# A change to a kernel

A Trainium2 kernel in Tile. Each change is traced through the code before it is run; then its result is given, and at the end why.

## The inputs

From the reference program:

~~~python
D_MODEL = 1024
BATCH = 1
SEQ = 256
DEPTH = 2
CHUNK = 64
D_MIX = D_MODEL
POOL_WINDOWS = (2, 4, 8, 16)
N_POOL_GROUPS = len(POOL_WINDOWS)
D_POOL = D_MIX // 4
POOL_GC = D_POOL // N_POOL_GROUPS
D_SGU = D_MIX // 2
SGU_HEADS = 4
SGU_HD = D_SGU // SGU_HEADS
SGU_BLOCK = 128
D_CONV = D_MIX - D_POOL - D_SGU
CONV_W = 3
D_IN = D_POOL + 2 * D_SGU + 3 * D_CONV
SPLITS = (D_POOL, D_POOL + D_SGU, D_POOL + 2 * D_SGU, D_POOL + 2 * D_SGU + D_CONV, D_POOL + 2 * D_SGU + 2 * D_CONV)
D_FF = (7 * D_MODEL) // 2
N_EXPERTS = 8
TOP_K = 2
N_DENSE = (DEPTH + 1) // 2
N_MOE = DEPTH // 2
EPS = 1e-6
kernel_name = "hybrid_pool_sgu_shortconv_moe"
_drawn_inputs = setup_inputs
def setup_inputs(seed: int = 0) -> dict:
    key = jax.random.key(seed)
    ks = jax.random.split(key, 24)
    def nrm(k, shape, scale):
        return jax.random.normal(k, shape, jnp.float32) * scale
    return {
        "x": nrm(ks[0], (BATCH, SEQ, D_MODEL), 1.0),
        "norm1_g": 1.0 + nrm(ks[1], (DEPTH, D_MODEL), 0.05),
        "w_in": nrm(ks[2], (DEPTH, D_MODEL, D_IN), D_MODEL ** -0.5),
        "pool_w": nrm(ks[3], (DEPTH, N_POOL_GROUPS, POOL_GC, POOL_GC), POOL_GC ** -0.5),
        "pool_scale": 1.0 + nrm(ks[4], (DEPTH, D_POOL), 0.1),
        "sgu_ln_g": 1.0 + nrm(ks[5], (DEPTH, D_SGU), 0.05),
        "sgu_ln_b": nrm(ks[6], (DEPTH, D_SGU), 0.02),
        "sgu_w": nrm(ks[7], (DEPTH, SGU_HEADS, SGU_BLOCK, SGU_BLOCK), SGU_BLOCK ** -0.5),
        "sgu_b": 1.0 + nrm(ks[8], (DEPTH, SGU_HEADS, SGU_BLOCK), 0.05),
        "conv_w": nrm(ks[9], (DEPTH, CONV_W, D_CONV), CONV_W ** -0.5),
        "group_g": 1.0 + nrm(ks[10], (DEPTH, D_MIX), 0.05),
        "w_out": nrm(ks[11], (DEPTH, D_MIX, D_MODEL), D_MIX ** -0.5),
        "norm2_g": 1.0 + nrm(ks[12], (DEPTH, D_MODEL), 0.05),
        "ffn_w_gate": nrm(ks[13], (N_DENSE, D_MODEL, D_FF), D_MODEL ** -0.5),
        "ffn_w_up": nrm(ks[14], (N_DENSE, D_MODEL, D_FF), D_MODEL ** -0.5),
        "ffn_w_down": nrm(ks[15], (N_DENSE, D_FF, D_MODEL), D_FF ** -0.5),
        "router_w": nrm(ks[16], (N_MOE, D_MODEL, N_EXPERTS), D_MODEL ** -0.5),
        "router_b": nrm(ks[17], (N_MOE, N_EXPERTS), 0.01),
        "moe_w_gate": nrm(ks[18], (N_MOE, N_EXPERTS, D_MODEL, D_FF), D_MODEL ** -0.5),
        "moe_w_up": nrm(ks[19], (N_MOE, N_EXPERTS, D_MODEL, D_FF), D_MODEL ** -0.5),
        "moe_w_down": nrm(ks[20], (N_MOE, N_EXPERTS, D_FF, D_MODEL), D_FF ** -0.5),
        "final_g": 1.0 + nrm(ks[21], (D_MODEL,), 0.05),
    }
def setup_inputs(seed=0):
    import zlib
    import numpy as np
    out = dict(_drawn_inputs(seed))
    spreads = {}
    factors = {'sgu_ln_b': 3.386, 'router_b': 4.577}
    for name, (base, spread) in spreads.items():
        noise = np.random.default_rng([zlib.crc32(name.encode()), seed]).standard_normal(out[name].shape)
        drawn = base * np.exp(spread * noise) if base else spread * noise
        out[name] = __import__('jax').numpy.asarray(drawn.astype(out[name].dtype))
    for name, factor in factors.items():
        out[name] = (out[name] * factor).astype(out[name].dtype)
    return out
~~~

## The kernel

This version passes the check below. Parts that the changes do not touch are left out, as marked.

~~~python
from contextlib import ExitStack
import concourse.bass as bass
import concourse.tile as tile
from concourse import mybir
from concourse._compat import with_exitstack
F32 = mybir.dt.float32
F32R = mybir.dt.float32r
BF16 = mybir.dt.bfloat16
I32 = mybir.dt.int32
AF = mybir.ActivationFunctionType
ALU = mybir.AluOpType
AX = mybir.AxisListType
PSUM = bass.MemoryType.PSUM
P = 128
D = 1024
T = 256
NB = T // P
KD = D // P
FF = 3584
NPAN = FF // 512
NE = 8
EPS = 1e-6
PAD = 16
OFF = 1000.0
NEG = -3.0e38
C_PS, C_CW, C_GA, C_GC, C_SB, C_RW = 0, 4, 16, 20, 24, 32
# ... lines 27 to 33 stand in the diff
                 w_in, w_out, w_gate, w_up, w_down, m_gate, m_up, m_down, out):
    nc = tc.nc
    NRAW, NWC, NWH = 7, 5, 8
    cst = ctx.enter_context(tc.tile_pool(name="cst", bufs=1))
    wp = ctx.enter_context(tc.tile_pool(name="wp", bufs=2))
    sb = ctx.enter_context(tc.tile_pool(name="sb", bufs=2))
    mxs = ExitStack()
    mx = mxs.enter_context(tc.tile_pool(name="mx", bufs=1))
    ps = ctx.enter_context(tc.tile_pool(name="ps", bufs=4, space=PSUM))
    def bank(tag, name):
        return ps.tile([P, 512], F32, tag=tag, name=name)
# ... lines 45 to 48 left out
    def panel_steps(n_exp):
        steps = []
        if n_exp == 1:
            flat = [(0, n) for n in range(NPAN)]
        else:
            flat = [(2 * p + j, n) for p in range(n_exp // 2) for n in range(NPAN) for j in range(2)]
        for i, (e, n) in enumerate(flat):
            last = i == len(flat) - 1
            steps.append(("G", e, n))
            if n_exp == 1 and not last and i > 0:
                steps.append(("D",) + flat[i - 1])
            steps.append(("U", e, n))
# ... lines 61 to 65 left out
    def add_ffn(steps, g, u, d):
        for kind, e, n in steps:
            src = {"G": g, "U": u, "D": d}[kind]
# ... lines 69 to 73 left out
    moe0 = 2 * len(order)
    add_ffn(moe_steps, m_gate, m_up, m_down)
    NW = len(order)
    extra = []
    HALF = (0, 2 * NW - 1)
    raws, conv, pos, slots = {}, {}, [0, 0, 0], {}
# ... lines 80 to 87 left out
    def w_dma(j, between=None):
        while pos[0] < min(j, NW):
            i = pos[0]
            tag, bufs = raw_tag(i)
# ... lines 92 to 98 left out
            for j2 in range(parts):
                q = slice(j2 * 2048 // parts, (j2 + 1) * 2048 // parts)
                nc.sync.dma_start(t[:, q], order[i][:, q])
                if between and j2 == 0:
# ... lines 103 to 105 left out
    def w_conv(j, eng=None):
        while pos[1] < min(j, 2 * NW):
            i = pos[1]
            w_dma(i // 2 + 1)
            r = raws[i // 2][:, (i % 2) * 1024:(i % 2 + 1) * 1024]
            h = wp.tile([P, 1024], F32R, tag="wh", name=f"wh{i}", bufs=NWH)
            lo = wp.tile([P, 1024], F32R, tag="wl", name=f"wl{i}", bufs=NWC)
            for q in [slice(0, 512), slice(512, 1024)] if i in HALF else [slice(0, 1024)]:
                nc.scalar.copy(h[:, q], r[:, q])
            e = eng or nc.vector
            cut = 704 if i >= 2 * NW - 4 else 1024
            e.tensor_tensor(lo[:, :cut], r[:, :cut], h[:, :cut].bitcast(F32), op=ALU.subtract)
            if cut < 1024:
                nc.gpsimd.tensor_tensor(lo[:, cut:], r[:, cut:], h[:, cut:].bitcast(F32), op=ALU.subtract)
            conv[i] = (h, lo)
            pos[1] += 1
            if i % 2:
                del raws[i // 2], r
    def piece(k, hold=False):
        i = pos[2]
        pos[2] += 1
        w_dma(NW)
# ... lines 128 to 134 stand in the diff
        first = pos[2]
        w_conv(first + NWC)
        return [piece(k, True) for _ in range(n)]
    def release(chain, n=NWC):
        with ExitStack() as st:
            for ins in chain:
                st.enter_context(tc.issue_after(ins.ins))
            w_conv(min(pos[2] + NWC, pos[1] + n))
    def mm3(o, xh, xl, wh, wl, start, stop):
        nc.tensor.matmul(o, xh, wh, start=start, stop=False)
        nc.tensor.matmul(o, xl, wh, start=False, stop=False)
        nc.tensor.matmul(o, xh, wl, start=False, stop=stop)
    xs = cst.tile([P, NB, D], F32, name="xs")
    con = cst.tile([P, N_CON], F32, name="con")
    par = cst.tile([P, C_WS], F32, name="par")
    rcnt = mx.tile([P, 2, T], F32, name="rcnt")
    wsT = mx.tile([P, 2, 4, P], F32, name="wsT")
    nc.sync.dma_start(xs[:, 0, :512], x[:P, :512])
    nc.scalar.dma_start(con[:, :P], consts[:, :P])
    nc.scalar.dma_start(par, params[:, :C_WS])
    w_dma(1, lambda: nc.sync.dma_start(xs[:, 0, 512:], x[:P, 512:]))
    nc.sync.dma_start(xs[:, 1], x[P:])
# ... lines 157 to 159 left out
    nc.sync.dma_start(con[:, P:], consts[:, P:K_RC])
    nc.sync.dma_start(rcnt, consts[:, K_RC:].rearrange("p (c t) -> p c t", c=2))
    def load_rows(l, eng):
        lnr = mx.tile([P, D], F32, tag="lnr", name=f"lnr{l}")
        eng.dma_start(lnr, rows[l].partition_broadcast(P))
        gbr = mx.tile([P, 512], F32, tag="gbr", name=f"gbr{l}")
        eng.dma_start(gbr, rows_s[l].partition_broadcast(P))
        return lnr, gbr
# ... lines 168 to 174 stand in the diff
    mhalf = cst.tile([P, 2], F32, name="mhalf")
    nc.vector.memset(mhalf, -0.5)
    nc.scalar.copy(mhalf[:, 1:2], mhalf[:, 0:1])
    ones_b = cst.tile([P, P], BF16, name="ones_b")
    nc.vector.memset(ones_b, 1.0)
    tri_b = cst.tile([P, P], BF16, name="tri_b")
    rwg = cst.tile([P, KD, NE], F32, name="rwg")
    def load_rest():
        nc.vector.tensor_copy(tri_b, con[:, K_TRI:K_TRI + P])
        nc.gpsimd.memset(wsT[64:, :, :, :64], 0.0)
        nc.vector.tensor_tensor(scg, par[:, C_PS:C_PS + 4], par[:, C_GA:C_GA + 4], op=ALU.mult)
        nc.vector.tensor_tensor(rwg, par[:, C_RW:C_RW + 64].rearrange("p (k e) -> p k e", k=KD),
                                par[:, C_N2 + 8:C_N2 + 16].unsqueeze(2).to_broadcast([P, KD, NE]), op=ALU.mult)
# ... lines 188 to 193 left out
    rb_t = cst.tile([P, NE], F32, name="rb_t")
    nc.gpsimd.dma_start(rb_t, rb.partition_broadcast(P))
    scg = cst.tile([P, 4], F32, name="scg")
    apad = mx.tile([P, 2, PAD + T], F32, name="apad")
    nc.gpsimd.memset(apad[:, :, :PAD], 0.0)
    s_t = mx.tile([P, 2, PAD + T], F32, name="s_t")
    nc.gpsimd.memset(s_t[:, :, :PAD], 0.0)
    t_t = mx.tile([P, 2, PAD + T], F32, name="t_t")
    nc.gpsimd.memset(t_t[:, :, :PAD], 0.0)
# ... lines 203 to 209 stand in the diff
        return (r, i) if ins else r
    last_junk = []
    def stats(b, nm, ins=False):
        junk = t2(f"junk{nm}{b}", BF16)
        last_junk[:] = [junk]
        ss = [col(f"ss{nm}{b}{i}") for i in range(2)]
        for i in range(2):
            q = slice(i * 512, (i + 1) * 512)
            nc.scalar.activation(junk, xs[:, b, q], AF.Square, scale=1.0 / 32.0, accum_out=ss[i])
        tot = col(f"tot{nm}{b}")
        nc.vector.scalar_tensor_tensor(tot, ss[0], EPS, ss[1], op0=ALU.add, op1=ALU.add)
        if ins:
            return (tot, *rstd_of(tot, f"rs{nm}{b}", True))
        return tot, rstd_of(tot, f"rs{nm}{b}")
    def transpose4(src, i, nm, tag="mm"):
        pt = bank(tag, f"tr{nm}")
        for c in range(4):
            nc.tensor.transpose(pt[:, c * P:(c + 1) * P], src[:, (i * 4 + c) * P:(i * 4 + c + 1) * P], ident)
        return pt
    def split(hi, lo, pt):
        return (nc.scalar.copy(hi, pt),
                nc.vector.tensor_tensor(lo, pt, hi.bitcast(F32), op=ALU.subtract))
    def big(name, dt=F32R):
        return sb.tile([P, KD, T], dt, tag="big", name=name, bufs=4)
    def scaled_T(b, nm, c0, hT, lT):
        pts = [transpose4(xs[:, b], i, f"{nm}{b}{i}").rearrange("p (c t) -> p c t", c=4) for i in range(2)]
# ... lines 236 to 245 left out
    def token_products(acc, hT, lT, groups, between=None):
        k0 = 0
        for gi, n in enumerate(groups):
            ws = group(2, n) if n > 1 else [piece(2)]
            for b in range(NB):
                tk = slice(b * P, (b + 1) * P)
                for j in range(2 * n):
                    kk = k0 + j
                    wh, wl = ws[j // 2]
# ... lines 255 to 258 left out
    def channel_products(acc, hT, lT):
        for c in range(2):
            wh, wl = piece(8)
# ... lines 262 to 277 left out
    def mixer(l, hT, lT, tots, rss, after):
        def token_panel(nm, tag):
            acc = [bank(tag, f"{nm}{l}{b}") for b in range(NB)]
            token_products(acc, hT, lT, (3, 1) if nm == "v" else (1, 1, 1, 1))
            return acc
        def channel_panel(nm, tag="mm"):
# ... lines 284 to 307 left out
        us = []
# ... lines 309 to 369 left out
        py = bank("dn", f"py{l}").rearrange("p (c t) -> p c t", c=2)
# ... lines 371 to 400 left out
        def project(acc, b, k, w, first, last):
            wh, wl = w
# ... lines 403 to 425 left out
        if l == 1:
            mxs.close()
            extra[:] = [ctx.enter_context(tc.tile_pool(name="wx", bufs=1)), pos[0]]
# ... lines 429 to 444 left out
    def dense_ffn(hT, lT, rss, after):
        gact, hTs, acc = {}, {}, {}
# ... lines 447 to 449 left out
        for kind, e, n in dense_steps:
            last = n == NPAN - 1
            if kind == "G" and n == 0:
                pp = [bank("mm", f"G0{b}") for b in range(NB)]
                token_products(pp, hT, lT, (3, 1))
                gs = []
                for b in range(NB):
                    gt = t2(f"sg0{b}")
# ... lines 458 to 460 left out
            elif kind == "G":
                for i in range(2):
                    pp = channel_products(bank("mm", f"G{n}{i}"), hT, lT)
                    gt = t2(f"sg{n}{i}")
# ... lines 465 to 467 left out
            elif kind == "U":
                for i in range(2):
                    pp = channel_products(bank("mm", f"U{n}{i}"), hT, lT)
                    if n == 0:
# ... lines 472 to 476 left out
                        gt = t2(f"sgT{i}")
                        nc.vector.tensor_tensor(v(gt), v(pt), rB, op=ALU.mult)
                    else:
                        gt = gact.pop((n, i))
                        nc.gpsimd.tensor_tensor(v(gt), v(gt), rB, op=ALU.mult)
                    nc.vector.tensor_tensor(gt, gt, pp, op=ALU.mult)
                    hh, hl = t2(f"hh{n}{i}", F32R), t2(f"hl{n}{i}", F32R)
                    split(hh, hl, gt)
                    hTs[n, i] = (v(hh), v(hl))
            else:
                if n == 0:
                    for b in range(NB):
                        for i in range(2):
                            acc[b, i] = bank("dn", f"dn{b}{i}")
                k0 = 0
                for g in (1, 3) if last else (1, 1, 1, 1):
                    ws = group(1, g) if g > 1 else [piece(1)]
                    for b in range(NB):
                        tk = slice(b * P, (b + 1) * P)
                        for j, (wh, wl) in enumerate(ws):
                            hh, hl = hTs[n, (k0 + j) // 2]
                            c = (k0 + j) % 2
                            for i in range(2):
                                q = slice(i * 512, (i + 1) * 512)
                                mm3(acc[b, i], hh[:, c, tk], hl[:, c, tk], wh[:, 0, q], wl[:, 0, q],
                                    n == 0 and k0 + j == 0, last and k0 + j == 3)
                        if last and k0 > 0:
                            with tc.high_priority():
                                for i in range(2):
                                    q = slice(i * 512, (i + 1) * 512)
                                    nc.vector.tensor_tensor(xs[:, b, q], acc[b, i], xs[:, b, q], op=ALU.add)
                            release(after(b))
                    k0 += g
    posm = cst.tile([P, NB, NE, 2], F32, name="posm")
# ... lines 511 to 517 stand in the diff
    rank = cst.tile([P, NB, NE], F32, name="rank")
    selb = cst.tile([P, NB, NE], BF16, name="selb")
    rsx = cst.tile([P, NB, 2], F32R, name="rsx")
    last_pow = []
    def route_block(b, xh, xl):
        pts = [transpose4(xs[:, b], i, f"r{b}{i}") for i in range(2)]
        xT = []
        for i in range(2):
            t = t2(f"rT{b}{i}")
            if i == 0:
                nc.scalar.copy(t, pts[i])
            else:
                nc.vector.tensor_copy(t, pts[i])
            xT.append(t.rearrange("p (c t) -> p c t", c=4))
        _, rs, pw = stats(b, "r", True)
        plt = bank("mm", f"plt{b}")
        for k in range(KD):
            nc.tensor.matmul(plt[:NE, :P], rwg[:, k], xT[k // 4][:, k % 4], start=k == 0, stop=k == KD - 1)
        lt = sb.tile([NE, P], F32, tag="lt", name=f"lt{b}")
        nc.vector.tensor_copy(lt, plt[:NE, :P])
        plb = bank("mm", f"plb{b}")
        nc.tensor.transpose(plb[:, :NE], lt, ident[:NE, :NE])
        nc.vector.scalar_tensor_tensor(lg[:, b], plb[:, :NE], rs, rb_t, op0=ALU.mult, op1=ALU.add)
        li = lg[:, b].unsqueeze(1).to_broadcast([P, NE, NE])
        lj = lg[:, b].unsqueeze(2).to_broadcast([P, NE, NE])
        gt = sb.tile([P, NE, NE], F32, tag="r64", name=f"r_gt{b}", bufs=2)
        eq = sb.tile([P, NE, NE], F32, tag="r64", name=f"r_eq{b}", bufs=2)
        nc.vector.tensor_tensor(gt, li, lj, op=ALU.is_gt)
        nc.vector.tensor_tensor(eq, li, lj, op=ALU.is_equal)
        nc.vector.tensor_tensor(eq, eq, tri8, op=ALU.mult)
        nc.vector.tensor_tensor(gt, gt, eq, op=ALU.add)
# ... lines 549 to 559 left out
        for _ in range(n):
            nc.tensor.matmul(pw, ones_b, last_junk[0], start=True, stop=True)
    def route_slots():
        pr = bank("mm", "prank")
# ... lines 564 to 574 left out
    def route_rest(pr):
        def s8(name):
            return cst.tile([P, NB, NE], F32, name=name)
        def s1(name):
            return cst.tile([P, NB, 1], F32, name=name)
        tmp, hot = s8("r_tmp"), [s8("r_o0"), s8("r_o1")]
        mx = [s1("r_m0"), s1("r_m1")]
        for r in range(2):
            nc.vector.tensor_scalar(hot[r], rank, float(r), None, op0=ALU.is_equal)
            nc.vector.tensor_tensor(tmp, hot[r], lg, op=ALU.mult)
            nc.vector.tensor_reduce(mx[r], tmp, axis=AX.X, op=ALU.add)
        ex, den, p1, p2 = s1("r_ex"), s1("r_den"), s1("r_p1"), s1("r_p2")
        nc.vector.tensor_tensor(ex, mx[1], mx[0], op=ALU.subtract)
        nc.scalar.activation(ex, ex, AF.Exp)
        nc.vector.tensor_scalar(den, ex, 1.0, None, op0=ALU.add)
        nc.vector.reciprocal(p1, den)
        nc.vector.tensor_tensor(p2, ex, p1, op=ALU.mult)
        comb = s8("r_comb")
        nc.vector.tensor_tensor(comb, hot[0], p1.to_broadcast([P, NB, NE]), op=ALU.mult)
        nc.vector.tensor_tensor(tmp, hot[1], p2.to_broadcast([P, NB, NE]), op=ALU.mult)
        nc.vector.tensor_tensor(comb, comb, tmp, op=ALU.add)
        nc.vector.tensor_copy(combx[:, :, :, 0], comb)
        nc.vector.tensor_tensor(combx[:, :, :, 1], comb, combx[:, :, :, 0].bitcast(F32), op=ALU.subtract)
        cm = cst.tile([P, 1], F32, name="r_cm")
        nc.vector.tensor_reduce(cm, pr[:, 16:24], axis=AX.X, op=ALU.max)
        nc.vector.tensor_copy(cmax, cm)
    def one_hot(p, nm):
        S = sb.tile([P, NB, 2, P], F32R, tag="S", name=f"S{nm}{p}", bufs=1)
        io = iotam.rearrange("p (h t) -> p h t", h=2).unsqueeze(1).to_broadcast([P, 2, 2, 64])
        for b in range(NB):
            nc.vector.tensor_tensor(S[:, b].rearrange("p j (h t) -> p j h t", h=2), io,
                                    posm[:, b, 2 * p:2 * p + 2].unsqueeze(3).to_broadcast([P, 2, 2, 64]),
                                    op=ALU.is_equal)
        return S
    def one_hot_T(S, e, nm):
        return slot_rest(slot_products(S, e, nm), e, nm)
    def slot_products(S, e, nm):
        j = e % 2
        pst = bank("mm", f"pst{nm}")
        for b in range(NB):
            nc.tensor.transpose(pst[:, b * P:(b + 1) * P], S[:, b, j].bitcast(F32), ident)
        for b in range(NB):
            nc.tensor.matmul(pst[:, T:T + 2], S[:, b, j], rsx[:, b], start=b == 0, stop=b == 1)
        for b in range(NB):
            nc.tensor.matmul(pst[:, T + 2:T + 4], S[:, b, j], combx[:, b, e], start=b == 0, stop=b == 1)
        return pst
    def slot_rest(pst, e, nm):
        ST = sb.tile([P, NB, P], F32R, tag="ST", name=f"ST{nm}", bufs=4)
        nc.scalar.copy(ST, pst[:, :T].rearrange("p (b t) -> p b t", b=NB))
        pv = pst[:, T:T + 4].rearrange("p (s h) -> p s h", h=2)
        rh = sb.tile([P, 2], F32, tag="rh", name=f"rh{nm}", bufs=2)
# ... lines 626 to 636 stand in the diff
        gather_low(px, i, X)
    def gather_products(S, xh, xl, i, nm, tag):
        px = bank(tag, f"px{nm}{i}").rearrange("p (c j t) -> p c j t", c=2, j=2)
        for c in range(2):
            q = slice((i * 2 + c) * P, (i * 2 + c + 1) * P)
            for b in range(NB):
                r = S[:, b].rearrange("p j t -> p (j t)")
                o = px[:, c].rearrange("p j t -> p (j t)")
                nc.tensor.matmul(o, xh[:, b, q], r, start=b == 0, stop=False)
                nc.tensor.matmul(o, xl[:, b, q], r, start=False, stop=b == 1)
        return px
# ... lines 648 to 670 stand in the diff
        nc.vector.scalar_tensor_tensor(yl, acc, rs[:, 1:2], yh.bitcast(F32), op0=ALU.mult, op1=ALU.subtract)
        return yh, yl
    def scatter(ys, i, nm):
        q = slice(i * 512, (i + 1) * 512)
        for b in range(NB):
            po = bank("mm", f"po{nm}{b}{i}")
            for m, (ST, y) in enumerate(ys):
                nc.tensor.matmul(po, ST[:, b], y[0], start=m == 0, stop=False)
                nc.tensor.matmul(po, ST[:, b], y[1], start=False, stop=m == len(ys) - 1)
# ... lines 680 to 687 stand in the diff
            before.setdefault(n, []).extend(todo)
        def pe_on(n, *todo):
            behind.setdefault(n, []).extend(todo)
        def next_piece(k):
            now[0] += 1
            for f in before.pop(now[0], []):
                f()
            return piece(k)
# ... lines 696 to 729 stand in the diff
            X[p] = x_tiles(p, "e")
        def third(e, todo):
            with tc.If(cnt[e] > 64):
                for o, a, w in todo:
                    mm(o, a, w, start=False, stop=False)
        def splits(m, i, s):
            y = {}
            def high():
                y["h"] = t2(f"yhe{m}{i}", F32R)
                nc.scalar.activation(y["h"], acc[m][i], AF.Copy, scale=rs[m][:, 1:2])
            def low():
                y["l"] = t2(f"yle{m}{i}", F32R)
                nc.vector.scalar_tensor_tensor(y["l"], acc[m][i], rs[m][:, 1:2], y["h"].bitcast(F32),
                                               op0=ALU.mult, op1=ALU.subtract)
            on(s, high)
            on(s + 1, low)
            return y
        def scatters(ys, i, s, nm):
            q = slice(i * 512, (i + 1) * 512)
            for b in range(NB):
                o = {}
                def products(b=b, o=o):
                    o["p"] = bank("mm", f"po{nm}{b}{i}")
                    for k, (m, y) in enumerate(ys):
                        mm(o["p"], ST[m][:, b], y["h"], start=k == 0, stop=False)
                        mm(o["p"], ST[m][:, b], y["l"], start=False, stop=k == len(ys) - 1)
                def add(b=b, o=o):
                    nc.vector.tensor_tensor(xs[:, b, q], o.pop("p"), xs[:, b, q], op=ALU.add)
                pe_on(s + b, products)
                on(s + b + 2, add)
        def chunk(p, i, s):
            o = {}
            def products():
                o["p"] = gather_products(Sp[p], xh, xl, i, f"e{p}", "mm")
            pe_on(s, products)
            on(s + 1, lambda: gather_high(o["p"], i, X[p]))
            on(s + 2, lambda: gather_low(o.pop("p"), i, X[p]))
        def slots(p, s):
            for j in range(2):
                e, o = 2 * p + j, {}
# ... lines 770 to 776 stand in the diff
            begin(0)
            for i in range(4):
                gather(Sp[0], xh, xl, i, X[0], "e0", "dn")
            nc.vector.tensor_scalar(heavy, light, -1.0, 1.0, op0=ALU.mult, op1=ALU.add)
            nc.vector.tensor_copy(cnti, pr[:, 16:24])
# ... lines 782 to 790 stand in the diff
            p, j = e // 2, e % 2
            pp = bank("mm", f"{kind}e{e}{n}")
            todo = []
# ... lines 794 to 860 stand in the diff
                    elif 2 <= n < 6:
                        chunk(p + 1, n - 2, s + D0 + 1)
                    elif n == 6:
                        for m in range(2):
                            on(s + G0 + 2 + 2 * m, lambda e=e, p=p, m=m: fold_high(X[p + 1], e + 1 + m))
                            on(s + G0 + 3 + 2 * m, lambda e=e, p=p, m=m: fold_low(X[p + 1], e + 1 + m))
                        slots(p + 1, s + D0)
                if j == 1 and n == 0 and p > 0:
                    for i in range(2):
                        ys = [(m, splits(m, i, s + (U0 + 1 if i else G0 + 1))) for m in (e - 3, e - 2)]
                        scatters(ys, i, s + (D0 if i else U0), f"e{e}")
                if e == NE - 1 and n == 5:
                    fin = extra[0].tile([P, D], F32, tag="rx", name="fin", bufs=1)
                    nc.scalar.dma_start(fin, rows[2].partition_broadcast(P))
                    fin_row[:] = [fin[:, :512], fin[:, 512:]]
# ... lines 876 to 887 stand in the diff
    def finish(nm):
        q = [slice(i * 512, (i + 1) * 512) for i in range(2)]
        xg = []
        for b in range(NB):
            t = t2(f"xf{nm}{b}")
            nc.gpsimd.tensor_tensor(t, xs[:, b, q[0]], fin_row[0], op=ALU.mult)
            xg.append(t)
        junk = [t2(f"fj{nm}{i}", BF16) for i in range(2)]
        ss = [[col(f"fs{nm}{b}{i}") for i in range(2)] for b in range(NB)]
        for i in range(2):
            for b in range(NB):
                nc.scalar.activation(junk[i], xs[:, b, q[i]], AF.Square, scale=1.0 / 32.0, accum_out=ss[b][i])
        rs = []
        for b in range(NB):
            tot = col(f"ft{nm}{b}")
            nc.vector.scalar_tensor_tensor(tot, ss[b][0], EPS, ss[b][1], op0=ALU.add, op1=ALU.add)
            rs.append(rstd_of(tot, f"fr{nm}{b}"))
        for b in range(NB):
            o = [t2(f"o{nm}{b}{i}") for i in range(2)]
            nc.scalar.activation(o[0], xg[b], AF.Copy, scale=rs[b])
            nc.vector.scalar_tensor_tensor(o[1], xs[:, b, q[1]], rs[b], fin_row[1], op0=ALU.mult, op1=ALU.mult)
            for i in range(2):
                (nc.scalar if i else nc.sync).dma_start(out[b * P:(b + 1) * P, q[i]], o[i])
    def overflow(xh, xl):
        cm = nc.values_load(cmax[0:1, 0:1], min_val=0, max_val=T)
        with tc.If(cm > P):
            nc.vector.tensor_scalar(posm, posm, -float(P), None, op0=ALU.add)
            for e in range(NE):
                if e % 2 == 0:
                    S = one_hot(e // 2, "v")
# ... lines 918 to 924 stand in the diff
                    nc.sync.dma_start(r, src)
                    res = []
                    for i in range(2):
                        h = wp.tile([P, 1024], F32R, tag="wh", name="vwh", bufs=NWH)
                        lo = wp.tile([P, 1024], F32R, tag="wl", name="vwl", bufs=NWC)
                        split(h, lo, r[:, i * 1024:(i + 1) * 1024])
                        res.append((h.rearrange("p (k n) -> p k n", k=k), lo.rearrange("p (k n) -> p k n", k=k)))
                    return res
                for n in range(NPAN):
                    pp = []
                    for wsrc in (m_gate, m_up):
                        pq = bank("mm", f"vp{e}{n}")
                        pp.append(pq)
                        for kh in range(2):
                            ws = conv3(wsrc[(e * NPAN + n) * 2 + kh], 2)
# ... lines 940 to 946 stand in the diff
                    pt = transpose4(ht, 0, f"v{e}{n}").rearrange("p (c t) -> p c t", c=4)
                    hh = t2(f"vhh{e}{n}", F32R).rearrange("p (c t) -> p c t", c=4)
                    hl = t2(f"vhl{e}{n}", F32R).rearrange("p (c t) -> p c t", c=4)
                    split(hh, hl, pt)
                    for kb in range(2):
                        halves = e == NE - 1 and n == NPAN - 1
                        ws = conv3(m_down[(e * NPAN + n) * 2 + kb], 2 if halves else 1)
                        for j in range(4):
                            kk, i = (j, kb) if halves else (kb * 2 + j // 2, j % 2)
                            h, lo = (t[:, j % 2] if halves else t[:, 0, i * 512:(i + 1) * 512] for t in ws[j // 2])
                            mm3(acc[i], hh[:, kk], hl[:, kk], h, lo, n == 0 and kk == 0, n == NPAN - 1 and kk == 3)
                for i in range(2):
                    scatter([(ST, y_split(acc[i], rs, i, f"v{e}"))], i, f"v{e}")
            finish("v")
    def entry(nm, c0):
        hT, lT = big(f"hT{nm}"), big(f"lT{nm}")
# ... lines 963 to 971 left out
    hT, lT, st, after = entry("a", C_N1)
# ... lines 973 to 979 left out
    hT, lT, st, _ = nxt
    nxt = entry("c", C_N1 + 8)
    dense_ffn(hT, lT, of(st, 1), nxt[3])
    hT, lT, st, _ = nxt
    xh = sb.tile([P, NB, D], F32R, tag="big", name="xh", bufs=4)
    xl = sb.tile([P, NB, D], F32R, tag="big", name="xl", bufs=4)
# ... lines 986 to 990 left out
    with tc.high_priority():
        pr = route_slots()
# ... lines 993 to 997 left out
def kernel(**inputs):
# ... lines 999 to 1003 left out
    def up_blocks(w):
        n, _, c = w.shape
        a = w.reshape(n, 2, 4, P, c // 512, 512).transpose(0, 4, 1, 3, 2, 5)
        return cc(a).reshape(-1, P, 2048)
    def down_blocks(w):
        n, r, _ = w.shape
        a = w.reshape(n, r // 256, 2, P, 1024).transpose(0, 1, 3, 2, 4)
        return cc(a).reshape(-1, P, 2048)
    def col_blocks(w):
        return cc(w.reshape(KD, P, 2, P).transpose(1, 2, 0, 3)).reshape(1, P, 2048)
# ... lines 1014 to 1019 left out
    par = np.zeros((P, N_PAR), np.float32)
    for l in range(2):
        for c in range(2):
            q = slice(c * P, (c + 1) * P)
# ... lines 1024 to 1027 left out
                par[:, C_CW + l * 6 + j * 2 + c] = f["conv_w"][l, j, q]
        par[:, C_SB + l * 4:C_SB + l * 4 + 4] = f["sgu_b"][l].T
    for c0, nm in ((C_N1, "norm1_g"), (C_N2, "norm2_g")):
        par[:, c0:c0 + 16] = f[nm].reshape(2, KD, P).transpose(2, 0, 1).reshape(P, 16)
    par[:, C_RW:C_RW + 64] = f["router_w"][0].reshape(KD, P, NE).transpose(1, 0, 2).reshape(P, 64)
    par[:, C_WS:] = f["sgu_w"].transpose(3, 0, 1, 2).reshape(P, -1)
    con = np.zeros((P, N_CON + 2 * T), np.float32)
    con[:, K_ID:K_ID + P] = np.eye(P)
# ... lines 1036 to 1042 stand in the diff
            con[h * 64:(h + 1) * 64, K_RC + c * T:K_RC + (c + 1) * T] = 1.0 / np.minimum(np.arange(T) + 1, win)
    ff_gate, ff_up = (np.concatenate([col_blocks(f[n][0, :, c:c + 256]) for c in range(0, FF, 256)])
                      for n in ("ffn_w_gate", "ffn_w_up"))
    ff_gate[:2] = up_blocks(f["ffn_w_gate"][:, :, :512])
    m_down = down_blocks(f["moe_w_down"][0])
    m_down[-2:] = cc(f["moe_w_down"][0, -1, -512:].reshape(4, P, 2, 512).transpose(2, 1, 0, 3)).reshape(2, P, 2048)
    arrays = {
        "x": f["x"].reshape(T, D),
        "rows": np.stack([np.concatenate([f["sgu_ln_g"][l], f["sgu_ln_b"][l]]) for l in range(2)]
# ... lines 1052 to 1054 left out
        "consts": con,
        "pool_w": f["pool_w"],
        "rb": f["router_b"][0],
        "w_in": np.concatenate(parts),
# ... lines 1059 to 1068 left out
    args = [nc.dram_tensor(k, v.shape, mybir.dt.from_np(v.dtype), kind="ExternalInput").ap()
            for k, v in arrays.items()]
    args.append(nc.dram_tensor("out_0_dram", (T, D), F32, kind="ExternalOutput").ap())
# ... lines 1072 to 1075 left out
~~~

## The check

Each version is built for the chip and then run in the instruction-level simulator with its race detector on. The run must end, and the outputs must be finite and agree with the reference within bounds. A version can fail by a data race, a semaphore race, a deadlock, NaN or inf, wrong values, a read of memory that it has not written, or a refusal by the build. The simulator fills memory that was never written with NaN and refuses most reads of bytes that still belong to an earlier tile. Tile gives a tile its slot at its first write; tiles of one tag take their slots in the order in which the code first writes them, while other ready work may be reordered; a deadlock over slots is found when the kernel is built.

## Change 1, to the kernel above

~~~diff
--- before.py
+++ after.py
@@ -27,7 +27,7 @@
 C_N1, C_N2 = 96, 112
 C_WS = 128
 N_PAR = C_WS + 2 * 4 * P
-K_ID, K_IO, K_TRI, K_T8, K_SW, K_RC = 0, P, 2 * P, 3 * P, 3 * P + 64, 4 * P + 64
+K_ID, K_IO, K_TRI, K_T8, K_SW, K_RC = 0, P, 2 * P, 3 * P, 3 * P + 64, 4 * P
 N_CON = K_RC
 @with_exitstack
 def trunk_kernel(ctx, tc, x, rows, rows_s, params, consts, pool_w, rb,
@@ -128,7 +128,7 @@
         if hold:
             assert i < pos[1]
         else:
-            w_conv(i + NWC)
+            w_conv(min(i + NWC, i - (i - moe0) % 4 + NWH) if i >= moe0 else i + NWC)
         h, lo = conv.pop(i)
         return (h.rearrange("p (k n) -> p k n", k=k), lo.rearrange("p (k n) -> p k n", k=k))
     def group(k, n):
@@ -168,7 +168,7 @@
     mix_rows = [load_rows(0, nc.sync)]
     ident = con[:, K_ID:K_ID + P]
     iotam = con[:, K_IO:K_IO + P]
-    swap = con[:, K_SW:K_SW + P]
+    pairs = con[:, K_SW:K_SW + 64]
     tri8 = con[:, K_T8:K_T8 + 64].rearrange("p (j i) -> p j i", j=8)
     ones = mx.tile([P, P], F32, name="ones")
     nc.vector.memset(ones, 1.0)
@@ -203,7 +203,7 @@
     def col(name):
         return sb.tile([P, 1], F32, tag="col", name=name, bufs=24)
     def t2(name, dt=F32):
-        return sb.tile([P, 512], dt, tag="t2", name=name, bufs=10)
+        return sb.tile([P, 512], dt, tag="t2", name=name, bufs=6)
     def rstd_of(ms, name, ins=False):
         r = col(name)
         i = nc.gpsimd.tensor_tensor(r, ms, mhalf[:, :1], op=ALU.pow)
@@ -511,7 +511,6 @@
     combx = cst.tile([P, NB, NE, 2], F32R, name="combx")
     light = cst.tile([P, NE], F32, name="light")
     heavy = cst.tile([P, NE], F32, name="heavy")
-    nlight = cst.tile([P, NE], F32, name="nlight")
     cnti = cst.tile([P, NE], I32, name="cnti")
     cmax = cst.tile([P, 1], I32, name="cmax")
     lg = cst.tile([P, NB, NE], F32, name="lg")
@@ -626,11 +625,7 @@
         rs = sb.tile([P, 2], F32, tag="rsl", name=f"rsl{nm}", bufs=4)
         nc.vector.tensor_copy(rh, pv[:, :, 0])
         nc.vector.tensor_tensor(rs, rh, pv[:, :, 1], op=ALU.add)
-        et = sb.tile([P, P], F32, tag="et", name=f"et{nm}", bufs=1)
-        nc.vector.scalar_tensor_tensor(et, swap, light[:, e:e + 1], ident, op0=ALU.mult, op1=ALU.add)
-        E = sb.tile([P, P], F32, tag="E", name=f"E{nm}", bufs=4)
-        nc.vector.tensor_scalar(E, et, rs[:, :1], None, op0=ALU.mult)
-        return ST, rs, E
+        return ST, rs
     def gather(S, xh, xl, i, X, nm, tag="mm"):
         px = gather_products(S, xh, xl, i, nm, tag)
         gather_high(px, i, X)
@@ -648,23 +643,23 @@
     def gather_high(px, i, X):
         for c in range(2):
             g = par[:, C_N2 + 8 + i * 2 + c:C_N2 + 9 + i * 2 + c]
-            nc.scalar.activation(X[0][:, i * 2 + c], px[:, c], AF.Copy, scale=g)
+            nc.scalar.activation(X[0][:, :, i * 2 + c], px[:, c], AF.Copy, scale=g)
     def gather_low(px, i, X):
         for c in range(2):
             g = par[:, C_N2 + 8 + i * 2 + c:C_N2 + 9 + i * 2 + c]
-            nc.vector.scalar_tensor_tensor(X[1][:, i * 2 + c], px[:, c], g,
-                                           X[0][:, i * 2 + c].bitcast(F32), op0=ALU.mult, op1=ALU.subtract)
+            nc.vector.scalar_tensor_tensor(X[1][:, :, i * 2 + c], px[:, c], g,
+                                           X[0][:, :, i * 2 + c].bitcast(F32), op0=ALU.mult, op1=ALU.subtract)
     def fold_high(X, e):
-        q = (slice(None), slice(None), e % 2, slice(64, P))
+        q = (slice(None), e % 2, slice(None), slice(64, P))
         nc.scalar.activation(X[0][q], X[0][q].bitcast(F32), AF.Copy, scale=heavy[:, e:e + 1])
     def fold_low(X, e):
-        q = (slice(None), slice(None), e % 2, slice(64, P))
+        q = (slice(None), e % 2, slice(None), slice(64, P))
         nc.vector.scalar_tensor_tensor(X[0][q], X[1][q].bitcast(F32), light[:, e:e + 1], X[0][q].bitcast(F32),
                                        op0=ALU.mult, op1=ALU.add)
     def x_tiles(p, nm):
         if p % 2 and nm == "e":
-            return [extra[0].tile([P, KD, 2, P], F32R, tag="xo", name=f"x{nm}{p}{i}", bufs=2) for i in range(2)]
-        return [sb.tile([P, KD, 2, P], F32R, tag="big", name=f"x{nm}{p}{i}", bufs=4) for i in range(2)]
+            return [extra[0].tile([P, 2, KD, P], F32R, tag="xo", name=f"x{nm}{p}{i}", bufs=2) for i in range(2)]
+        return [sb.tile([P, 2, KD, P], F32R, tag="big", name=f"x{nm}{p}{i}", bufs=4) for i in range(2)]
     def y_split(acc, rs, i, nm):
         yh, yl = t2(f"yh{nm}{i}", F32R), t2(f"yl{nm}{i}", F32R)
         nc.scalar.activation(yh, acc, AF.Copy, scale=rs[:, 1:2])
@@ -680,8 +675,13 @@
             nc.vector.tensor_tensor(xs[:, b, q], po, xs[:, b, q], op=ALU.add)
     fin_row = []
     def moe(xh, xl, pr):
-        gs, us, hTs, acc = {}, {}, {}, {}
-        X, ST, rs, E, Sp, cnt = {}, {}, {}, {}, {}, {}
+        acc = {}
+        gs, us, hf = (sb.tile([P, w], F32, tag=m, name=m, bufs=1) for m, w in (("gs", 512), ("us", 512), ("hf", 256)))
+        hh, hl = (sb.tile([P, 512], F32R, tag=m, name=m, bufs=1) for m in ("hh", "hl"))
+        def cols(t, w):
+            return t.rearrange("p (c t) -> p c t", t=w)
+        X, ST, rs, Sp, cnt, cntA, cntD = {}, {}, {}, {}, {}, {}, {}
+        EN = mybir.EngineType
         mm = nc.tensor.matmul
         before, behind, now = {}, {}, [-1]
         def on(n, *todo):
@@ -696,34 +696,35 @@
         def piece_done():
             for f in behind.pop(now[0], []):
                 f()
-        def turn(e, n, s, pe, late):
-            b = {}
+        def turn(e, n, s, pe, late, hh, hl):
             def turned():
-                g, u = gs.pop((e, n)), us.pop((e, n))
-                b["g"], b["u"] = bank("mm", f"gt{e}{n}"), bank("mm", f"ut{e}{n}")
-                for src, o in ((g, b["g"]), (u, b["u"])):
-                    for c in range(4):
-                        q = slice(c * P, (c + 1) * P)
-                        mm(o[:, q], src[:, q], E[e], start=True, stop=True)
-            def silu():
-                b["sg"] = t2(f"esg{e}{n}")
-                nc.scalar.activation(b["sg"], b.pop("g"), AF.Silu)
-            def times():
-                b["h"] = t2(f"eh{e}{n}")
-                nc.vector.tensor_tensor(b["h"], b.pop("u"), b.pop("sg"), op=ALU.mult)
-            def high():
-                b["hh"] = t2(f"ehh{e}{n}", F32R)
-                nc.scalar.copy(b["hh"], b["h"])
-            def low():
-                b["hl"] = t2(f"ehl{e}{n}", F32R)
-                nc.vector.tensor_tensor(b["hl"], b["h"], b["hh"].bitcast(F32), op=ALU.subtract)
-            def fold_h():
-                hh, hl, h = (b.pop(k).rearrange("p (c t) -> p c t", c=4) for k in ("hh", "hl", "h"))
-                nc.vector.scalar_tensor_tensor(hh[:, :, 64:], hh[:, :, 64:].bitcast(F32), nlight[:, e:e + 1],
-                                               h[:, :, 64:], op0=ALU.mult, op1=ALU.add)
-                hTs[e, n] = (hh, hl)
+                with tc.If(cnt[e] > 64) as c:
+                    for i in range(4):
+                        q = slice(i * P, (i + 1) * P)
+                        nc.tensor.transpose(turn_t[:, q], gs[:, q], ident)
+                with c.Else():
+                    for i in range(8):
+                        mm(turn_t[:, i * 64:(i + 1) * 64], (us if i > 3 else gs)[:, i % 4 * P:(i % 4 + 1) * P], pairs,
+                           start=True, stop=True)
+            def first():
+                with tc.If(cntA[e] > 64) as c:
+                    nc.scalar.copy(hh, turn_t)
+                with c.Else():
+                    nc.scalar.activation(hf, turn_t[:, :256], AF.Silu)
+            def second():
+                with tc.If(cntD[e] > 64) as c:
+                    nc.vector.tensor_tensor(hl, turn_t, hh.bitcast(F32), op=ALU.subtract)
+                with c.Else():
+                    nc.vector.tensor_tensor(hf, turn_t[:, 256:], hf, op=ALU.mult)
+            def third_():
+                with tc.If(cntA[e] <= 64):
+                    nc.scalar.copy(cols(hh, P)[:, :, :64], cols(hf, 64))
+            def fourth():
+                with tc.If(cntD[e] <= 64):
+                    nc.vector.tensor_tensor(cols(hh, P)[:, :, 64:], cols(hf, 64), cols(hh, P)[:, :, :64].bitcast(F32),
+                                            op=ALU.subtract)
             pe_on(s + pe, turned)
-            for d, f in zip(late, (silu, times, high, low, fold_h)):
+            for d, f in zip(late, (first, second, third_, fourth)):
                 on(s + d, f)
         def begin(p):
             Sp[p] = one_hot(p, "e")
@@ -770,7 +771,7 @@
                 def products(e=e, o=o):
                     o["p"] = slot_products(Sp[p], e, f"e{e}")
                 def rest(e=e, o=o):
-                    ST[e], rs[e], E[e] = slot_rest(o.pop("p"), e, f"e{e}")
+                    ST[e], rs[e] = slot_rest(o.pop("p"), e, f"e{e}")
                 pe_on(s + 2 * j, products)
                 on(s + 2 * j + 1, rest)
         with tc.high_priority():
@@ -782,9 +783,15 @@
             for e in range(2):
                 fold_high(X[0], e)
                 fold_low(X[0], e)
-        nc.vector.tensor_scalar(nlight, light, -1.0, None, op0=ALU.mult)
         for e in range(NE):
-            cnt[e] = nc.values_load(cnti[0:1, e:e + 1], engines=[mybir.EngineType.PE], min_val=0, max_val=T)
+            cnt[e], cntA[e], cntD[e] = (nc.values_load(cnti[0:1, e:e + 1], engines=[t], min_val=0, max_val=T)
+                                        for t in (EN.PE, EN.Activation, EN.DVE))
+        turn_t = bank("mm", "turn_t")
+        nc.vector.memset(turn_t, 0.0)
+        for t in (gs, us, hf):
+            nc.gpsimd.memset(t, 0.0)
+        for t in (hh, hl):
+            nc.gpsimd.tensor_copy(t, gs)
         flat = [(e, n) for kind, e, n in moe_steps if kind == "G"]
         G0, U0, D0 = 0, 4, 8
         def gate_up(kind, e, n):
@@ -794,67 +801,71 @@
             for kh in range(4):
                 wh, wl = next_piece(2)
                 for k in range(2):
-                    mm(pp, X[p][0][:, kh * 2 + k, j], wh[:, k], start=kh + k == 0, stop=False)
-                    todo.append((pp, X[p][1][:, kh * 2 + k, j], wh[:, k]))
+                    mm(pp, X[p][0][:, j, kh * 2 + k], wh[:, k], start=kh + k == 0, stop=False)
+                    todo.append((pp, X[p][1][:, j, kh * 2 + k], wh[:, k]))
                 for k in range(1 if kh == 3 else 2):
-                    mm(pp, X[p][0][:, kh * 2 + k, j], wl[:, k], start=False, stop=False)
+                    mm(pp, X[p][0][:, j, kh * 2 + k], wl[:, k], start=False, stop=False)
                 if kh < 3:
                     piece_done()
             third(e, todo)
-            mm(pp, X[p][0][:, KD - 1, j], wl[:, 1], start=False, stop=True)
+            mm(pp, X[p][0][:, j, KD - 1], wl[:, 1], start=False, stop=True)
             piece_done()
-            t = t2(f"e{kind}{e}{n}")
-            nc.scalar.copy(t, pp)
-            (gs if kind == "G" else us)[e, n] = t
+            if kind == "G":
+                with tc.If(cntA[e] > 64) as c:
+                    nc.scalar.activation(gs, pp, AF.Silu, scale=rs[e][:, :1])
+                with c.Else():
+                    nc.scalar.activation(gs, pp, AF.Copy, scale=rs[e][:, :1])
+                return
+            with tc.If(cntA[e] <= 64):
+                nc.scalar.activation(us, pp, AF.Copy, scale=rs[e][:, :1])
+            with tc.If(cntD[e] > 64):
+                nc.vector.scalar_tensor_tensor(gs, pp, rs[e][:, :1], gs, op0=ALU.mult, op1=ALU.mult)
         def down(e, n):
             if n == 0:
                 acc[e] = [bank("dn", f"edn{e}{i}") for i in range(2)]
-            hh, hl = hTs.pop((e, n))
             todo = []
             for kk in range(4):
                 wh, wl = next_piece(1)
                 for i in range(2):
                     q = slice(i * 512, (i + 1) * 512)
-                    mm(acc[e][i], hh[:, kk], wh[:, 0, q], start=n == 0 and kk == 0, stop=False)
-                    todo.append((acc[e][i], hl[:, kk], wh[:, 0, q]))
+                    mm(acc[e][i], cols(hh, P)[:, kk], wh[:, 0, q], start=n == 0 and kk == 0, stop=False)
+                    todo.append((acc[e][i], cols(hl, P)[:, kk], wh[:, 0, q]))
                 if kk < 3:
                     for i in range(2):
-                        mm(acc[e][i], hh[:, kk], wl[:, 0, i * 512:(i + 1) * 512], start=False, stop=False)
+                        mm(acc[e][i], cols(hh, P)[:, kk], wl[:, 0, i * 512:(i + 1) * 512], start=False, stop=False)
                     piece_done()
             third(e, todo)
             for i in range(2):
-                mm(acc[e][i], hh[:, 3], wl[:, 0, i * 512:(i + 1) * 512], start=False, stop=n == NPAN - 1)
+                mm(acc[e][i], cols(hh, P)[:, 3], wl[:, 0, i * 512:(i + 1) * 512], start=False, stop=n == NPAN - 1)
             piece_done()
-        def down_last(e, n):
-            hh, hl = hTs.pop((e, n))
+        def down_last(e, n, hh, hl):
             for i in range(2):
                 todo = []
                 for j2 in range(2):
                     wh, wl = next_piece(2)
                     for k in range(2):
                         kk = j2 * 2 + k
-                        mm(acc[e][i], hh[:, kk], wh[:, k], start=False, stop=False)
-                        todo.append((acc[e][i], hl[:, kk], wh[:, k]))
+                        mm(acc[e][i], cols(hh, P)[:, kk], wh[:, k], start=False, stop=False)
+                        todo.append((acc[e][i], cols(hl, P)[:, kk], wh[:, k]))
                     for k in range(2 - j2):
-                        mm(acc[e][i], hh[:, j2 * 2 + k], wl[:, k], start=False, stop=False)
+                        mm(acc[e][i], cols(hh, P)[:, j2 * 2 + k], wl[:, k], start=False, stop=False)
                     if j2 == 0:
                         piece_done()
                 third(e, todo)
-                mm(acc[e][i], hh[:, 3], wl[:, 1], start=False, stop=True)
+                mm(acc[e][i], cols(hh, P)[:, 3], wl[:, 1], start=False, stop=True)
                 piece_done()
                 y = y_split(acc[e][i], rs[e], i, f"e{e}")
                 scatter([(ST[e], y)], i, "l")
-        EN = mybir.EngineType
         with tc.manual_schedule(engines={EN.PE, EN.Activation, EN.DVE, EN.SP}):
             for it, (e, n) in enumerate(flat):
                 p, j = e // 2, e % 2
                 s = now[0] + 1
                 last = it == len(flat) - 1
                 if it > 0:
-                    turn(*flat[it - 1], s, G0, (G0 + 1, G0 + 2, G0 + 3, U0, U0 + 1))
+                    turn(*flat[it - 1], s, G0, (G0 + 1, G0 + 2, G0 + 3, U0), hh, hl)
                 if it == 0:
-                    on(s + G0 + 2, lambda: route_rest(pr))
-                    slots(0, s + U0)
+                    on(s + G0, lambda: route_rest(pr))
+                    slots(0, s + G0)
                 if j == 1 and p + 1 < NE // 2:
                     if n == 1:
                         on(s + D0, lambda p=p: begin(p + 1))
@@ -876,12 +887,15 @@
                 gate_up("G", e, n)
                 gate_up("U", e, n)
                 if last:
-                    turn(e, n, s, D0, (D0 + 1, D0 + 1, D0 + 2, D0 + 3, D0 + 3))
+                    hh_l, hl_l = t2("hh_l", F32R), t2("hl_l", F32R)
+                    for t in (hh_l, hl_l):
+                        nc.gpsimd.tensor_copy(t, xs[:, 0, :512])
+                    turn(e, n, s, D0, (D0 + 1, D0 + 1, D0 + 2, D0 + 3), hh_l, hl_l)
                 if it > 0:
                     down(*flat[it - 1])
             for i in range(2):
                 scatters([(e - 1, splits(e - 1, i, now[0] + 1 + i))], i, now[0] + 2 + i, f"e{e - 1}")
-            down_last(e, n)
+            down_last(e, n, hh_l, hl_l)
             for k in sorted(set(before) | set(behind)):
                 for f in behind.pop(k, []) + before.pop(k, []):
                     f()
@@ -918,7 +932,7 @@
                     X = x_tiles(e // 2, "v")
                     for i in range(4):
                         gather(S, xh, xl, i, X, f"v{e}")
-                ST, rs, _ = one_hot_T(S, e, f"v{e}")
+                ST, rs = one_hot_T(S, e, f"v{e}")
                 acc = [bank("dn", f"vdn{e}{i}") for i in range(2)]
                 def conv3(src, k):
                     r = wp.tile([P, 2048], F32, tag="raw", name="vraw", bufs=NRAW)
@@ -940,7 +954,7 @@
                             for k in range(4):
                                 kk = kh * 4 + k
                                 h, lo = ws[k // 2]
-                                mm3(pq, X[0][:, kk, e % 2], X[1][:, kk, e % 2], h[:, k % 2], lo[:, k % 2], kk == 0, kk == KD - 1)
+                                mm3(pq, X[0][:, e % 2, kk], X[1][:, e % 2, kk], h[:, k % 2], lo[:, k % 2], kk == 0, kk == KD - 1)
                     gt, ht = t2(f"vsg{e}{n}"), t2(f"vh{e}{n}")
                     nc.scalar.activation(gt, pp[0], AF.Silu, scale=rs[:, :1])
                     nc.vector.scalar_tensor_tensor(ht, pp[1], rs[:, :1], gt, op0=ALU.mult, op1=ALU.mult)
@@ -1036,7 +1050,7 @@
     con[:, K_IO:K_IO + P] = np.arange(P) - OFF
     con[:, K_T8:K_T8 + 64] = np.tril(np.ones((8, 8)), -1).reshape(1, 64)
     con[:, K_TRI:K_TRI + P] = np.triu(np.ones((P, P)), 1)
-    con[:, K_SW:K_SW + P] = np.roll(np.eye(P), 64, axis=1)
+    con[:, K_SW:K_SW + 64] = np.tile(np.eye(64), (2, 1))
     for c in range(2):
         for h in range(2):
             win = 2 ** (1 + c * 2 + h)
~~~

### Trace

1. Hunks in order.
- `K_RC` becomes 4*P, so `con` shrinks.
- `piece` gets a `min` in its `w_conv` bound.
- `swap` becomes `pairs`, 64 columns.
- Tag `t2` goes from 10 slots to 6.
- `nlight`, `et` and `E` go; `slot_rest` returns two values.
- `X` becomes [P, 2, KD, P] in the gather, fold, gate/up and overflow code.
- `moe` gets single tiles `gs`, `us`, `hf`, `hh`, `hl`, and `cntA`, `cntD` beside `cnt`.
- `turn` gets four If stages over one persistent PSUM tile, `turn_t`, tag `mm`.
- `slots(0, …)` and `route_rest` move to `s + G0`.
- The last turn and `down_last` use `hh_l`, `hl_l` of tag `t2`.

2. Constants. `K_SW` = 3*128+64 = 448, plus 64 is 512 = `K_RC`. `pairs` reads 448:512, and the host writes `np.tile(np.eye(64), (2, 1))`, [128, 64], there. They fit exactly.

3. `w_conv` bound. With r = (i - moe0) % 4 the second term is i - r + 8. For r = 0, 1, 2, 3 that is i+8, i+7, i+6, i+5, so the minimum is always i + 5 = i + NWC. The hunk changes nothing.

4. `X` layout. `px[:, c]` is [P, 2, 128] and so is `X[0][:, :, i*2+c]`. Fold index `(:, e % 2, :, 64:P)` and matmul index `[:, j, kh*2+k]` match. The overflow path uses `[:, e % 2, kk]`. Consistent.

5. Arithmetic, light expert. `rs` is now the scale on `gs` and `us`, per slot row. The product with `pairs` gives row u plus row u+64 in each 64-column block: gate in `turn_t[:, :256]`, up in 256:512. `first` writes the silu to `hf`, `second` multiplies, `third_` rounds into columns :64 and `fourth` puts the remainder in 64:. The old `E` gave the same sum, and `fold_h` the same remainder. Heavy: `gs` = silu, then times up, transposed, split into `hh` and `hl`. `hl` is read only in `third`, under `cnt[e] > 64`. All right.

6. First reads. `gs`, `us`, `hf` are memset, `hh` and `hl` copied from `gs`, `turn_t` memset, `hh_l` and `hl_l` copied from `xs`. Could `rs[0]` be missing at the end of G in trip 0? `rest` runs before pieces 1 and 3, and the activation follows piece 3. `route_rest` runs before piece 0, ahead of `slot_products`. Present. GpSimd touches only SBUF there, so operands are legal (the Trainium skill bars GpSimd from PSUM).

7. PSUM. `turn_t` keeps one of four `mm` banks, leaving three. At p > 0, n = 0: `pp` of U, `po` b=0 (after s+4) and `po` b=1 (after s+5) make three; the adds at s+6 and s+7 free two. In trip 0: `turn_t`, `pr`, `pp`, `pst`, and `pr` is last read before piece 0. Enough. `dn` is unchanged.

8. `t2` with six slots, dense part. After U(n-1), `hTs` holds four; G(n) takes two, making six. D(n-1) frees four before U(n). In the last trip D(5) is not appended before U(6), so U(6)'s splits wait for D(5)'s matmuls. Those do not need U(6)'s splits, and no manual schedule stands here, so other ready work may go ahead. No cycle shows. The mixer's uses are in lines left out and stay undecided.

9. `t2` in a middle moe trip, j = 1, n = 0, p > 0. i=0 takes four tiles at s+1 and s+2. i=1 `high` takes two before piece s+5: six. Its `low` takes two before s+6. i=0's last readers are the b=1 products behind s+5, issued earlier on PE. The wait can be met.

10. `t2` at the end. Call N the last piece before `down_last`. `hh_l`, `hl_l` hold two slots, since `down_last` reads them for i=0 and again for i=1. For expert 6:
- i=0: `high` before N+1, `low` before N+2, products b=0 behind N+2, b=1 behind N+3.
- i=1: `high` before N+2, `low` before N+3, products behind N+3 and N+4.

11. Walk `down_last`, i=0. Piece N+1: `yhe6 0` is slot 3. Piece N+2: `yle6 0` is slot 4 and `yhe6 1` slot 5. After the closing matmul, `piece_done()` runs the b=0 products. Then `y = y_split(acc[e][i], rs[e], i, f"e{e}")`: `yh` on ScalarE is slot 6, and `yl` on VectorE is the seventh tile.

12. Which slot can be free for `yl`? `hh_l` and `hl_l` are read by i=1's matmuls, still to come. `yhe6 0` and `yle6 0` are read by the b=1 products behind N+3. `yhe6 1` is read behind N+3 and N+4. `yh` is read by the coming scatter. None is releasable before the scatter's first matmul that reads `yl`.

13. What PE issues next is `scatter([(ST[e], y)], i, "l")`, whose second matmul `mm(po, ST[:, b], y[1]…)` reads `yl`. Only after it comes `next_piece` N+3 and then the b=1 products. All this stands inside `tc.manual_schedule(engines={EN.PE, EN.Activation, EN.DVE, EN.SP})`, so PE keeps the written order. PE waits for `yl`, `yl` waits for a slot, and the slot waits for PE work behind that wait. Could earlier tiles shrink the count? All six are counted with a reader still ahead, so no. With ten slots the same point needed seven or so and fitted.

14. Other places. `gs` written at the end of G follows `turned` behind piece s+0; `hh` rewritten at s+1 follows the previous `down`. Tile orders both.

15. Weighing. The arithmetic, constants and banks hold. The seventh `t2` tile in `down_last` closes a cycle on every run, provided the manual schedule keeps PE in trace order. The forecast is a deadlock over slots, found when the kernel is built.

Verdict before the run: it deadlocks (chance of passing: 9 in 100).

### Result

The version deadlocked.

~~~text
DeadlockException: Deadlock detected!
Tile yle70_14182 (needed by I-14184, InstTensorScalarPtr from kernel.py::666) is waiting for a slot of tag 't2' of pool 'sb' (bufs=6); all of that tag's slots are held by hh_l_14086, hl_l_14087, yhe60_14159, yhe61_14167, yhe70_14181, yle60_14165.
If the tiles on a line above must be live at the same time, raise bufs= for their tag or give some of them another tag.
  line 1086, in kernel: with tile.TileContext(nc) as tc:
~~~

## Trying a fix

Steps 11 to 13 found this fault: `yle70` is the seventh `t2` tile against `bufs=6`, and the message names step 12's six holders. The repair must place expert 7's pair elsewhere; the last `turned` frees the equally large slots `gs` and `us`.

~~~diff
--- before.py
+++ after.py
@@ -661,6 +661,6 @@
             return [extra[0].tile([P, 2, KD, P], F32R, tag="xo", name=f"x{nm}{p}{i}", bufs=2) for i in range(2)]
         return [sb.tile([P, 2, KD, P], F32R, tag="big", name=f"x{nm}{p}{i}", bufs=4) for i in range(2)]
-    def y_split(acc, rs, i, nm):
-        yh, yl = t2(f"yh{nm}{i}", F32R), t2(f"yl{nm}{i}", F32R)
+    def y_split(acc, rs, i, nm, ys=None):
+        yh, yl = ys or (t2(f"yh{nm}{i}", F32R), t2(f"yl{nm}{i}", F32R))
         nc.scalar.activation(yh, acc, AF.Copy, scale=rs[:, 1:2])
         nc.vector.scalar_tensor_tensor(yl, acc, rs[:, 1:2], yh.bitcast(F32), op0=ALU.mult, op1=ALU.subtract)
@@ -855,5 +855,6 @@
                 mm(acc[e][i], cols(hh, P)[:, 3], wl[:, 1], start=False, stop=True)
                 piece_done()
-                y = y_split(acc[e][i], rs[e], i, f"e{e}")
+                ys = [sb.tile([P, 512], F32R, tag=m, name=f"yl_{m}{i}", bufs=1) for m in ("gs", "us")]
+                y = y_split(acc[e][i], rs[e], i, f"e{e}", ys)
                 scatter([(ST[e], y)], i, "l")
         with tc.manual_schedule(engines={EN.PE, EN.Activation, EN.DVE, EN.SP}):
~~~

At most six `t2` tiles then live at once: `hh_l`, `hl_l` and expert 6's four. The last `turned`, behind the first piece of `down`, ends the reads of `gs` and `us`; for i=1 the pair waits only for the scatter that PE issued before. No space is added. The `mm` banks need at most four, each freed by adds already in order. The risk is a fault that this build error hid, such as one in the new If blocks. Chance of passing: 72 in 100.

The patched version passed the check.

The run confirms that the `t2` cycle is gone and that the slots of `gs` and `us` can be reused; the patched version was not run on a chip. It cures the fault and keeps `bufs=6`, but i=1's split must wait for i=0's scatter. "each freed by adds already in order" is false in that three `add` calls for expert 6 run only in the closing loop. Their three banks are still held at the last `scatter`, whose two products use the fourth bank in turn. "The repair must place expert 7's pair elsewhere" is too strict as well: the message also allows more `bufs` or another tag for some of the other holders. No other place needs mending.

## Why change 1 failed

The deciding rule, from the check's text and the code: a tile takes its slot at its first write and keeps it until its last use, here a read. When all slots of a tag are held, at least one must come free without the tile that waits for a slot. Here every holder has a reader on PE behind the `scatter` matmul that reads the waiting `yl`, and PE keeps its written order. Before the change, `bufs=10` for `t2` protected these lines.

On a chip. The build stops while the instructions are being ordered, so no program exists and nothing reaches a chip.

The trace in hindsight. Steps 11 to 13 decided it and hold: they followed PE's order to the scatter. Step 1's count of four If stages leaves out `turned`, which holds an If as well, so `turn` has five functions with an If. Step 8 rests partly on left-out lines for the mixer and for where the last dense "D" steps stand; steps 13 and 15 take PE's written order under `tc.manual_schedule` as a premise, which the reported cycle fits. The patched version keeps six `t2` slots and passes, so the dense, mixer and middle-trip use of `t2` in steps 8 and 9 caused no failure, and the check found none in what steps 5 to 7 say of values, first reads and `mm` banks. No second fault was named.

To carry over. When a tag's `bufs` is cut or longer-lived tiles are put on it, count the live tiles wherever their lives overlap, the end of a loop with deferred work included. Where the count exceeds `bufs`, check that some holder's last use can finish without waiting, on any engine, for work that needs the new tile.
